# A change to a kernel

A Trainium2 kernel in Tile. Each change is traced through the code before it is run; then its result is given, and at the end why.

## The inputs

From the reference program:

~~~python
D_MODEL = 2048
BATCH = 1
SEQ = 256
DEPTH = 2
HEAD_DIM = 128
FOX_HEADS = D_MODEL // (2 * HEAD_DIM)
NSA_HEADS = D_MODEL // (2 * HEAD_DIM)
NSA_GROUP_SIZE = 4
NSA_KV_GROUPS = NSA_HEADS // NSA_GROUP_SIZE
FOX_W = FOX_HEADS * HEAD_DIM
NSA_W = NSA_HEADS * HEAD_DIM
NSA_KV_W = NSA_KV_GROUPS * HEAD_DIM
ROPE_DIM = HEAD_DIM // 4
ROPE_THETA = 500000.0
CMP_LEN = 32
CMP_STRIDE = 16
CMP_HIDDEN = 256
SLC_LEN = 64
SLC_TOP = 16
WINDOW = 512
FOX_Q_BLOCK = 128
NSA_Q_BLOCK = 64
FFN_HIDDEN = ((8 * D_MODEL + 3 * 256 - 1) // (3 * 256)) * 256
EPS = 1e-6
NEG_INF = -1e30
FORCE_SCORE = 1e6
IN_SIZES = [FOX_W, FOX_W, FOX_W, FOX_HEADS, NSA_W,
            NSA_KV_W, NSA_KV_W, NSA_KV_W, NSA_KV_W, NSA_KV_W, NSA_KV_W,
            NSA_HEADS * 3, D_MODEL, D_MODEL]
IN_W = sum(IN_SIZES)
kernel_name = "fox_nsa_parallel_hybrid"
_drawn_inputs = setup_inputs
def setup_inputs(seed: int = 0) -> dict:
    key = jax.random.key(seed)
    ks = jax.random.split(key, 24)
    f32 = jnp.float32
    def w(k, shape, fan_in):
        return jax.random.normal(k, shape, f32) * (fan_in ** -0.5)
    def gain(k):
        return 1.0 + 0.02 * jax.random.normal(k, (DEPTH, D_MODEL), f32)
    L = DEPTH
    return {
        "x": jax.random.normal(ks[0], (BATCH, SEQ, D_MODEL), f32),
        "norm_mix_pre": gain(ks[1]),
        "norm_mix_post": gain(ks[2]),
        "norm_ffn_pre": gain(ks[3]),
        "norm_ffn_post": gain(ks[4]),
        "w_in": w(ks[5], (L, D_MODEL, IN_W), D_MODEL),
        "fox_forget_bias": jax.random.uniform(ks[6], (L, FOX_HEADS), f32, 1.0, 4.0),
        "cmp_k_pe": 0.1 * jax.random.normal(ks[7], (L, CMP_LEN, HEAD_DIM), f32),
        "cmp_k_w1": w(ks[8], (L, CMP_LEN * HEAD_DIM, CMP_HIDDEN), CMP_LEN * HEAD_DIM),
        "cmp_k_w2": w(ks[9], (L, CMP_HIDDEN, HEAD_DIM), CMP_HIDDEN),
        "cmp_v_pe": 0.1 * jax.random.normal(ks[10], (L, CMP_LEN, HEAD_DIM), f32),
        "cmp_v_w1": w(ks[11], (L, CMP_LEN * HEAD_DIM, CMP_HIDDEN), CMP_LEN * HEAD_DIM),
        "cmp_v_w2": w(ks[12], (L, CMP_HIDDEN, HEAD_DIM), CMP_HIDDEN),
        "w_up_fox": w(ks[13], (L, FOX_W, D_MODEL), FOX_W),
        "w_up_nsa": w(ks[14], (L, NSA_W, D_MODEL), NSA_W),
        "w_out": w(ks[15], (L, D_MODEL, D_MODEL), D_MODEL),
        "w_ffn_gate": w(ks[16], (L, D_MODEL, FFN_HIDDEN), D_MODEL),
        "w_ffn_up": w(ks[17], (L, D_MODEL, FFN_HIDDEN), D_MODEL),
        "w_ffn_down": w(ks[18], (L, FFN_HIDDEN, D_MODEL), FFN_HIDDEN),
    }
def setup_inputs(seed=0):
    import zlib
    import numpy as np
    out = dict(_drawn_inputs(seed))
    spreads = {}
    factors = {'norm_ffn_post': 3.556, 'cmp_k_pe': 4.977}
    for name, (base, spread) in spreads.items():
        noise = np.random.default_rng([zlib.crc32(name.encode()), seed]).standard_normal(out[name].shape)
        drawn = base * np.exp(spread * noise) if base else spread * noise
        out[name] = __import__('jax').numpy.asarray(drawn.astype(out[name].dtype))
    for name, factor in factors.items():
        out[name] = (out[name] * factor).astype(out[name].dtype)
    return out
~~~

## The kernel

This version passes the check below. Parts that the changes do not touch are left out, as marked.

~~~python
import math
from collections import deque
from contextlib import ExitStack
import numpy as np
import concourse.bass as bass
import concourse.tile as tile
from concourse import mybir
from concourse._compat import with_exitstack
F32 = mybir.dt.float32
F32R = mybir.dt.float32r
BF16 = mybir.dt.bfloat16
I32 = mybir.dt.int32
AF = mybir.ActivationFunctionType
OP = mybir.AluOpType
AX = mybir.AxisListType
DEPTH, SEQ, DM = 2, 256, 2048
HD = 128
FH, NH, NG, HG = 8, 8, 2, 4
FOXW = FH * HD
FFN = 5632
IN_W = 9760
ROPE = 32
CL, CS, CHID = 32, 16, 256
NC = (SEQ - CL) // CS + 1
THETA = 500000.0
EPS = 1e-6
NEG = -1e30
SCALE = HD ** -0.5
C_FQ, C_FK, C_FV, C_FF = 0, 1024, 2048, 3072
C_NQ, C_NKC, C_NVC, C_NKS, C_NVS, C_NKW, C_NVW = 3080, 4104, 4360, 4616, 4872, 5128, 5384
C_NG, C_GF, C_GN = 5640, 5664, 7712
KT = DM // 128
FFN_PARTS = ((0, 5), (5, 11))
SEVEN = 2
SLOTS = 37
RAWS = 5
IDLE = (10, 1)
LAG = (3, 4)
SKEW = 6
KEPT = (1, 1)
ROOM_OUT = 10
REST = 2
ROOM_MIX = 16
ROOM_DOWN = 9
def host_consts():
    parts, at = [], {}
    pos = 0
    def put(name, a):
        nonlocal pos
        full = np.zeros((128, a.shape[1]), np.float32)
        full[: a.shape[0]] = a
        at[name] = (pos, a.shape[0], a.shape[1])
        parts.append(full)
        pos += a.shape[1]
    f = np.float32
    i = np.arange(128)
# ... lines 57 to 60 left out
    def table(p):
        ang = p.astype(f)[:, None] * inv[None, :]
        c, s = np.cos(ang).astype(f), np.sin(ang).astype(f)
        return np.concatenate([c, c], 1), np.concatenate([-s, s], 1)
# ... lines 65 to 85 left out
CONSTS, AT = host_consts()
@with_exitstack
def trunk(ctx: ExitStack, tc: tile.TileContext, I: dict, consts: bass.AP, out: bass.AP):
    nc = tc.nc
    cp = ctx.enter_context(tc.tile_pool(name="cp", bufs=1))
    sp = ctx.enter_context(tc.tile_pool(name="sp", bufs=2))
    rp = ctx.enter_context(tc.tile_pool(name="rp", bufs=RAWS))
    S = ctx.enter_context(tc.tile_pool(name="S", bufs=SLOTS))
    banks = [ctx.enter_context(tc.tile_pool(name=f"b{i}", bufs=1, space=bass.MemoryType.PSUM)) for i in range(8)]
    dp = ctx.enter_context(tc.tile_pool(name="dp", bufs=1, space=bass.MemoryType.DRAM))
    ctx.enter_context(tc.manual_schedule())
    act, dve, pool, pe = nc.scalar, nc.vector, nc.gpsimd, nc.tensor
    def slot(shape, dt, name):
        return S.tile(shape, dt, tag="s", name=name)
    stage = {}
    def open_stage(name):
        stage["guard"] = tc.tile_pool(name=name, bufs=2, side="right")
        stage["pool"] = stage["guard"].__enter__()
    def close_stage():
        stage.pop("guard").__exit__(None, None, None)
        del stage["pool"]
    def small(shape, dt, name, bufs=2):
        return sp.tile(shape, dt, tag=name, name=name, bufs=bufs)
    def staged(shape, dt, name, bufs=2):
        return stage["pool"].tile(shape, dt, tag=name, name=name, bufs=bufs)
    use = {"main": deque(range(4)), "side": deque(range(4, 8))}
    def bank(i, name):
        return banks[i].tile([128, 512], F32, tag="b", name=name)
    def next_bank(kind, name):
        i = use[kind].popleft()
        use[kind].append(i)
        return bank(i, name)
    def main_ps(name):
        return next_bank("main", name)
    def side_ps(name):
        return next_bank("side", name)
    def f32(ap):
        return ap.bitcast(F32)
    def copy(eng, o, i, scale=None):
        if eng is act:
            act.activation(o, i, AF.Copy, scale=1.0 if scale is None else scale)
        elif scale is None:
            dve.tensor_copy(o, i)
        else:
            dve.tensor_scalar(o, i, scale, None, op0=OP.mult)
    def split(hi, lo, src, scale=None):
        copy(act, hi, src, scale)
        if scale is None:
            dve.tensor_tensor(lo, src, f32(hi), op=OP.subtract)
        else:
            dve.scalar_tensor_tensor(lo, src, scale, f32(hi), op0=OP.mult, op1=OP.subtract)
    x_in = I["x"][0]
    def load_x(src, xs):
        for t in range(2):
            for i in range(2):
                nc.sync.dma_start(xs[t][i], src[t * 128:(t + 1) * 128, i * 1024:(i + 1) * 1024])
        return xs
    def x_tiles(t):
        return [slot([128, 1024], F32, f"x{t}{i}") for i in range(2)]
    gp = slot([128, 2, 128], F32, "gp")
    gst, pst = gp[:64, 0], gp[:, 1]
    ct = cp.tile([128, consts.shape[1]], F32, name="ct")
    junk = cp.tile([128, 512], BF16, name="junk")
    warm = cp.tile([128, 2], F32, name="warm")
    dve.memset(junk, 0.0)
    dve.memset(warm[:, 0:1], -0.5)
    def load_gains(k):
        v = I[("norm_mix_pre", "norm_ffn_pre")[k]]
        nc.scalar.dma_start(gst[k * 32:(k + 1) * 32, :], v.rearrange("l (k p) -> (l k) p", p=128))
    nc.sync.dma_start(ct[:, 0:128], consts[:, 0:128])
    load_gains(0)
    copy(act, warm[:, 1:2], warm[:, 0:1])
    def cst(name):
        o, r, n = AT[name]
        return ct[:r, o:o + n]
    ident, tri = cst("ident"), cst("tri")
    ones = tri[:, 127:128].to_broadcast([128, 128])
    fb = cp.tile([128, DEPTH, 8], F32, name="fb")
    identb = cp.tile([128, 128], BF16, name="identb")
    masks = cp.tile([128, 288], BF16, name="masks")
    rows = cst("rows")
    def late_gen():
        nc.scalar.dma_start(ct[:, 128:], consts[:, 128:])
        load_gains(1)
        for k, nm in enumerate(("cmp_k_pe", "cmp_v_pe")):
            nc.scalar.dma_start(pst[k * 64:(k + 1) * 64, :], I[nm].rearrange("l p d -> (l p) d"))
# ... lines 172 to 174 left out
        for _ in range(6):
# ... lines 176 to 184 left out
    gT = cp.tile([128, 64], F32, name="gT")
    peT = cp.tile([128, 128], F32, name="peT")
    units = []
    def stream(w, k0, nk, c0, n, per=2):
        ids = []
        for k in range(k0, k0 + nk, per):
            ids.append(len(units))
            units.append({"src": (w, k, c0), "per": per, "n": n})
        return ids
    st = {"raw": 0, "split": 0, "steps": None, "next": 2, "alive": 0, "seen": 0, "calls": 0}
    def emit_raw(i):
        u = units[i]
        (w, k, c0), per, n = u["src"], u["per"], u["n"]
        t = rp.tile([128, 1024], F32, tag="raw", name="raw")
        u["raw"] = t[:, :per * n].rearrange("p (k n) -> p k n", k=per)
        nc.sync.dma_start(u["raw"], w[k * 128:(k + per) * 128, c0:c0 + n].rearrange("(k p) n -> p k n", p=128))
    def split_sums(g, u):
        def parts(src):
            hi, lo = slot([128, 2, 512], F32R, "wh"), slot([128, 2, 512], F32R, "wl")
            copy(act, hi, src)
            return hi, lo
        def low(hi, lo, src):
            dve.tensor_tensor(lo, src, f32(hi), op=OP.subtract)
        rg, ru = g.pop("raw"), u.pop("raw")
        gh, gl = parts(rg)
        q = (slot if g.get("own") else staged)([128, 2, 512], F32R, "wq")
        copy(act, q[:, 0], ru[:, 1])
        low(gh, gl, rg)
# ... lines 213 to 221 left out
        low(yh, yl, rg)
        g["right"] = [(h[:, i], l[:, i]) for h, l, i in
                      ((gh, gl, 0), (gh, gl, 1), (q[:, 0:1], q[:, 1:2], 0), (yh, yl, 1),
                       (xh, xl, 0), (yh, yl, 0), (xh, xl, 1))]
    def split_unit(i):
        u = units[i]
        while st["raw"] < min(i + RAWS, len(units)):
            emit_raw(st["raw"])
            st["raw"] += 1
        if "block" in u:
            yield from split_sums(u, units[u["block"]])
            return
        hi = slot([128, u["per"], u["n"]], F32R, "wh")
        lo = slot([128, u["per"], u["n"]], F32R, "wl")
        split(hi, lo, u.pop("raw"))
        u["hi"], u["lo"] = hi, lo
    room = {"ahead": 4, "slots": 16, "slow": False}
    def budget(units_alive, ahead=4):
        room["slots"], room["ahead"] = 2 * units_alive, ahead
    def advance():
        if st["steps"] is None:
            st["steps"] = split_unit(st["split"])
        st["alive"] += st["next"]
        try:
            st["next"] = next(st["steps"])
        except StopIteration:
            st["split"] += 2 if "block" in units[st["split"]] else 1
            st["steps"], st["next"] = None, 3 if st["split"] < len(units) and units[st["split"]].get("own") else 2
    def ensure(i):
        st["seen"] = max(st["seen"], i + 1)
        until = min(st["seen"] + room["ahead"], len(units))
        st["calls"] += 1
        if room["slow"] and st["calls"] % 2:
            until = 0
        late = st["split"] <= i
        while st["split"] <= i:
            advance()
        for _ in range(2 - late if st["split"] < 24 else 1 - late):
            if st["split"] < until and st["alive"] + st["next"] <= room["slots"]:
                advance()
    def finish(i):
        u = units[i]
        st["alive"] -= 0 if u.get("second") else 7 if u.get("own") else 6 if "block" in u else 2
        units[i]["hi"] = units[i]["lo"] = units[i]["right"] = None
    side = deque()
    waiting = deque()
    width = {"n": 2}
    def step(g):
        try:
            next(g)
            return True
        except StopIteration:
            return False
    def pump(n=1):
        for _ in range(n):
            while len(side) < width["n"] and waiting:
                side.append(waiting.popleft())
            if not side:
                return
            g = side.popleft()
            if step(g):
                side.append(g)
    def drain():
        while side or waiting:
            pump()
    class Once:
        def __init__(self, g):
            self.g, self.have, self.over = g, set(), False
        def __iter__(self):
            return self
        def __next__(self):
            try:
                self.have.update((next(self.g) or "").split())
            except StopIteration:
                self.over = True
                raise
        def need(self, key):
            while str(key) not in self.have and not self.over:
                step(self)
    def part(ids, ps, lhs, u, j, t, n, before=None):
# ... lines 302 to 313 left out
    def first_part(ps, lhs, u):
        hi, lo = units[u]["hi"], units[u]["lo"]
        n = units[u]["n"]
        for k in range(2):
            for i in range(2):
                pe.matmul(ps[0][:, :n], lhs(0, k)[i], hi[:, k, :], start=k == 0 and i == 0, stop=False)
        for k in range(2):
            pe.matmul(ps[0][:, :n], lhs(0, k)[0], lo[:, k, :], start=False, stop=False)
    def chunk(ids, lhs, evac, before=None, skew=0, head=0, on_t0=None, beside=None,
              after=None):
        n = units[ids[0]]["n"]
        ps = [main_ps(f"acc{t}") for t in range(2)]
        groups, j = [], 0
        while j < len(ids):
            size = head if j == 0 and head else skew if skew and j == len(ids) - skew else 1
            groups.append(range(j, j + size))
            j += size
        for gi, g in enumerate(groups):
            for t in range(2):
                for j in g:
                    ensure(ids[j])
                    if ids[j] == 0 and t == 0:
                        first_part(ps, lhs, 0)
                    else:
                        part(ids, ps, lhs, ids[j], j, t, n, before)
                    if t:
                        finish(ids[j])
                        if beside is not None:
                            step(beside)
                        if after is not None:
                            after(j)
                    pump()
                if gi == len(groups) - 1:
                    evac(t, ps[t][:, :n])
                    if t == 0 and on_t0 is not None:
                        on_t0()
    def product(ps, left, right, first, last):
        (ah, al), (bh, bl) = left, right
        pe.matmul(ps, ah, bh, start=first, stop=False)
        pe.matmul(ps, ah, bl, start=False, stop=False)
        pe.matmul(ps, al, bh, start=False, stop=last)
    def square_chunk(pairs, lhs, sums, between, evac, before=None, together=True, load=None,
                     skew=0, on_t0=None, lead=0):
        use["side"] = deque([7, 6] if lead else [7])
        at = {1: 6, 5: 1, 6: 0, 7: 7, 2: 4, 4: 5, 3: 3, 8: 2} if lead else {1: 2, 5: 0, 6: 1, 7: 6, 2: 4, 4: 5, 3: 3}
        ps = {}
        begun, last = set(), len(pairs) - 1
        def acc(f):
            if f not in ps:
                ps[f] = bank(at[f], f"acc{f}")
            return ps[f]
# ... lines 365 to 388 left out
        def pair_steps(ps_):
            return [(p, i, t) for p in ps_ for i in range(2) for t in range(2)]
# ... lines 391 to 416 left out
        at[8] = 2
# ... lines 418 to 421 left out
    def transpose4(dst, srcs):
        for j, s in enumerate(srcs):
            pe.transpose(dst[:, j * 128:(j + 1) * 128], s, ident)
    def rstd_of(ss, name, scaled=False):
        a = small([128, 8], F32, "nw", 4)
        r = small([128, 2], F32, name, 4)
# ... lines 428 to 439 left out
    def rope(x, heads, cos, sin, rows=128):
        h = ROPE // 2
        ta = small([128, 8, ROPE], F32, "ropea", 1)
        tb = small([128, 8, ROPE], F32, "ropeb", 1)
        a, b = ta[:rows, :heads], tb[:rows, :heads]
        pool.tensor_tensor(a, x[:, :, 0:ROPE], cos[:, None, :].to_broadcast([rows, heads, ROPE]), op=OP.mult)
        pool.tensor_tensor(b[:, :, 0:h], x[:, :, h:ROPE],
                           sin[:, None, 0:h].to_broadcast([rows, heads, h]), op=OP.mult)
        pool.tensor_tensor(b[:, :, h:ROPE], x[:, :, 0:h],
                           sin[:, None, h:ROPE].to_broadcast([rows, heads, h]), op=OP.mult)
        pool.tensor_tensor(x[:, :, 0:ROPE], a, b, op=OP.add)
    def to_aT(aT, t, c, x, gcol, spread=False, quick=False):
# ... lines 452 to 460 left out
        src = [tps[j // size][:, j % size * 128:(j % size + 1) * 128] for j in range(4)]
# ... lines 462 to 465 left out
        aT[t][c] = a
    def start_gen(t, xs, aT, rs, gcol):
        ss = small([128, 4], F32, "ss", 4)
        def rows(c):
            return xs[t][c // 2][:, (c % 2) * 512:(c % 2) * 512 + 512]
# ... lines 471 to 480 left out
    def quarters(v):
        return [[i[:, k:k + 512] for i in v[t] for k in (0, 512)] for t in range(2)]
    def turn_gen(t, ys, ssy, xs, aT, rs, gcol, keep, prompt):
        ry = rstd_of(ssy, "ry")
        if not prompt:
            yield "ry"
        ss = small([128, 4], F32, "ss", 4)
        x = quarters(xs)[t]
        def add(c):
            dve.scalar_tensor_tensor(x[c], ys[t][c], ry[:, 0:1], x[c], op0=OP.mult, op1=OP.add)
        add(0)
        add(1)
        for _ in range(LAG[t]):
            yield "add"
        for c in range(4):
            if c < 2:
                add(c + 2)
            to_aT(aT, t, c, x[c], gcol)
            act.activation(junk, x[c], AF.Square, accum_out=ss[:, c:c + 1])
            yield str(c)
        for i in range(2):
            nc.sync.dma_start(keep[t * 128:(t + 1) * 128, i * 1024:(i + 1) * 1024], xs[t][i])
        for _ in range(KEPT[t]):
            yield "kept"
        rs[t] = rstd_of(ss, "rs", True)
        yield "rs"
    def end_gen(t, ys, ssy, xs):
        ry = rstd_of(ssy, "ry")
        x = quarters(xs)[t]
        def store(queue, c):
            queue.dma_start(out[0, t * 128:(t + 1) * 128, c * 512:(c + 1) * 512], x[c])
# ... lines 512 to 518 left out
        yield "end"
    def sum_evac(ys, ssy, gb, c, partial, place):
        v = slice((c % 2) * 512, (c % 2) * 512 + 512)
        def go(t, p):
            y = ys[t][c]
            if partial:
                dve.tensor_tensor(y, p, y, op=OP.add)
                p = y
            act.activation(junk, p, AF.Square, accum_out=ssy[t][:, c:c + 1])
            ys[t][c] = place(t) or y
            def times_gain():
                dve.tensor_tensor(ys[t][c], p, gb[c // 2][:, v], op=OP.mult)
            return times_gain
        return go
    def gather(ps, y, hu, partial):
        add = lambda o, a, b: dve.tensor_tensor(o, a, b, op=OP.add)
        if not partial:
            copy(act, y[0][0], ps[1])
            add(hu[:, 0], ps[6], y[0][0])
            add(y[1][0], ps[7], hu[:, 0])
            add(y[0][1], ps[5], hu[:, 0])
            add(y[1][1], ps[5], y[1][0])
            return
        copy(act, hu[:, 0], ps[1])
        add(y[0][0], ps[1], y[0][0])
        add(hu[:, 1], ps[6], hu[:, 0])
        add(hu[:, 0], ps[7], hu[:, 1])
        add(hu[:, 1], ps[5], hu[:, 1])
        add(y[1][0], y[1][0], hu[:, 0])
        add(hu[:, 0], ps[5], hu[:, 0])
        add(y[0][1], y[0][1], hu[:, 1])
        add(y[1][1], y[1][1], hu[:, 0])
    def gain_rows(v, gb):
        for i in range(2):
            nc.sync.dma_start(gb[i], bass.AP(tensor=v.tensor, offset=v.offset + i * 1024,
                                             ap=[[0, 128], [1, 1024]]))
        return gb
    def softmax(dst, src, nm, sm):
        act.activation(dst, src, AF.Exp, bias=nm, accum_out=sm)
    def pv(o, v, p, first, last):
        (vh, vl), (ph, pl) = v, p
        pe.matmul(o, vh, ph, start=first, stop=False)
        pe.matmul(o, vh, pl, start=False, stop=False)
        pe.matmul(o, vl, ph, start=False, stop=last)
    def qk(o, q, k, more):
        (qh, ql), (kh, kl) = q, k
        pe.matmul(o, qh, kh, start=True, stop=False)
        pe.matmul(o, qh, kl, start=False, stop=False)
        pe.matmul(o, ql, kh, start=False, stop=not more)
    def store_o(oT, h, o):
        if h % 2 == 0:
            oT[h // 2] = slot([128, 2, 2, 256], F32R, "oT")
        t = oT[h // 2]
        split(t[:, h % 2, 0, :], t[:, h % 2, 1, :], o[:, :256])
    def fox_head(L, h):
# ... lines 574 to 594 left out
        P = slot([128, 384], F32, "P")
# ... lines 596 to 604 left out
        PT = slot([128, 2, 384], F32R, "PT")
# ... lines 606 to 615 left out
    def nsa_scores(L, h, q):
# ... lines 617 to 631 left out
        P = slot([128, 800], F32, "nP")
# ... lines 633 to 635 left out
        for t, b, src, at, n in pieces:
# ... lines 637 to 642 left out
        for t, b, src, at, n in pieces:
            dve.tensor_scalar(P[:, at:at + n], P[:, at:at + n], nm[:, 3, t, b:b + 1], None, op0=OP.mult)
        return P
    def nsa_pair(L, h, rest):
        nq, nv, vc, oT = L["nq"], L["nv"], L["vc"], L["onsa"]
        g = h // HG
        for _ in range(rest):
# ... lines 650 to 656 left out
        P = []
# ... lines 658 to 663 left out
        PA = []
# ... lines 665 to 673 left out
        for j, (p, at) in enumerate([(p, at) for p in P for at in (768, 784)]):
            pe.transpose(tc_[:NC, j * 128:(j + 1) * 128], p[:, at:at + NC], ident)
        PB, PC = slot([128, 2, 512], F32R, "PB"), slot([128, 2, 512], F32R, "PC")
# ... lines 677 to 703 left out
        src = bass.AP(tensor=tp.tensor, offset=tp.offset,
                      ap=[list(tp.ap[0]), [1, CL], [256, NG], [CS, NC]])
# ... lines 706 to 748 left out
        for _ in range(4):
# ... lines 750 to 791 left out
    def gates_gen(L, l):
# ... lines 793 to 810 left out
        for _ in range(4):
# ... lines 812 to 816 left out
        C = staged([128, 2, 256], F32R, "C", 1)
# ... lines 818 to 825 left out
        yield
    def squares(left, right, k0, nk, own=False, skew=0, lead=0):
        ks = range(k0, k0 + nk, 2)
        pairs = [[None, None] for k in ks]
# ... lines 830 to 832 left out
        for p, i in order:
            w, col = (left, right)[i]
            pairs[p][i] = stream(w, ks[p], 2, col, 512)[0]
        for g, u in pairs[lead:lead + SEVEN]:
            units[g].update(block=u, own=own)
            units[u]["second"] = True
        return pairs
    def plan(l):
        w = I["w_in"][l]
        P = {}
# ... lines 843 to 859 left out
        w = I["w_out"][l]
        P["out"] = [squares((w, 0), (w, 512), 0, KT, True, 0, 2),
                    [stream(w, 0, KT, 512 * c, 512) for c in (2, 3)]]
        P["ffn"], P["down"] = [], []
        for c0, c1 in FFN_PARTS:
            for c in range(c0, c1):
                if c < 2:
                    a = stream(I["w_ffn_gate"][l], 0, KT, 512 * c, 512)
                    P["ffn"].append((a, stream(I["w_ffn_up"][l], 0, KT, 512 * c, 512)))
                    continue
                P["ffn"].append(squares((I["w_ffn_gate"][l], 512 * c), (I["w_ffn_up"][l], 512 * c), 0, KT))
            w, k0, nk = I["w_ffn_down"][l], 4 * c0, 4 * (c1 - c0)
            P["down"].append([squares((w, 1024 * i), (w, 1024 * i + 512), k0, nk, False, SKEW * i if c0 else 0) for i in range(2)])
# ... lines 873 to 875 left out
    def run_layer(l, P, aT, rs, turns, x_src, x_mid, x_next):
        def lhs_a(t, kt):
            a = aT[t][kt // 4]
            return a[:, kt % 4, 0, :], a[:, kt % 4, 1, :]
        def wait_a(t, kt):
            turns[t].need(kt // 4)
            if t and kt == 4:
                budget(8)
            if l == 0 and kt % 4 == 2 and kt < 12:
                turns[t].need(kt // 4 + 1)
        open_stage(f"mix{l}")
        L = {"bl": {}, "ch": {}, "onsa": {}, "ofox": {}, "ps": {}}
        L["kT"] = [staged([128, 2, 528], F32R, "kT") for g in range(NG)]
        nq = L["nq"] = [slot([128, 1024], F32, f"nq{t}") for t in range(2)]
        L["kcvc"] = slot([128, 2, 512], F32, "kcvc")
        L["kskw"] = slot([128, 2, 512], F32, "kskw")
        nv = L["nv"] = [slot([128, 2, 512], F32R, f"nv{t}") for t in range(2)]
        sg = L["sg"] = staged([128, 2, 32], F32, "sg")
        def nsa_evac(c):
            lo, hi = C_FF + 432 * c, C_FF + 432 * (c + 1)
            def go(t, p):
                turns[t].need("rs")
                eng = act if t == 0 else dve
                r = rs[t][:, 0:1]
                for nm, at, n in segs:
                    a, b = max(at, lo), min(at + n, hi)
                    if a >= b:
                        continue
                    src, o = p[:, a - lo:b - lo], slice(a - at, b - at)
                    if nm == "ff":
                        copy(eng, sg[:, t, 0:8][:, o], src, r)
                    elif nm == "ng":
                        copy(eng, sg[:, t, 8:32][:, o], src, r)
                    elif nm == "nq":
                        copy(eng, nq[t][:, o], src, rs[t][:, 1:2])
                    elif nm == "kc":
                        copy(eng, L["kcvc"][:, t, o], src, r)
                    elif nm in ("ks", "kw"):
                        k = 0 if nm == "ks" else 256
                        copy(eng, L["kskw"][:, t, k + o.start:k + o.stop], src, r)
                    else:
                        k = 0 if nm == "vs" else 256
                        o = slice(k + o.start, k + o.stop)
                        split(nv[t][:, 0, o], nv[t][:, 1, o], src, r)
            return go
        width["n"] = 2
        for i, (c, ids) in enumerate(P["nsa"]):
# ... lines 923 to 931 left out
            if i == 1:
                L["w2"] = staged([128, 2, 2, 128], F32, "w2", 1)
                for k, nm in enumerate(("cmp_k_w2", "cmp_v_w2")):
                    nc.scalar.dma_start(L["w2"][:, k], I[nm][l].rearrange("(k p) n -> p k n", p=128))
# ... lines 936 to 948 left out
        def fox_evac(c):
            o = slice((c % 2) * 512, (c % 2) * 512 + 512)
            def go(t, p):
                eng = act if t == 0 else dve
                if c < 2:
                    copy(eng, fq[t][:, o], p, rs[t][:, 1:2])
                elif c < 4:
                    copy(eng, fk[t][:, o], p, rs[t][:, 0:1])
                else:
                    v = fv[t][c - 4] = slot([128, 2, 512], F32R, "fv")
                    split(v[:, 0, :], v[:, 1, :], p, rs[t][:, 0:1])
            return go
# ... lines 961 to 972 left out
        def lhs_o(oT):
            def go(t, kt):
                o = oT[kt // 2][:, kt % 2]
                return o[:, 0, t * 128:(t + 1) * 128], o[:, 1, t * 128:(t + 1) * 128]
            return go
        def mix_gen(t, c, rest=0):
            for _ in range(rest):
                yield
            m = mix[t][c // 2][:, (c % 2) * 512:(c % 2) * 512 + 512]
            tp = side_ps("mT")
            transpose4(tp, [m[:, j * 128:(j + 1) * 128] for j in range(4)])
            a = slot([128, 4, 2, 128], F32R, "mixT")
            split(a[:, :, 0, :], a[:, :, 1, :], tp.rearrange("p (k t) -> p k t", k=4))
            mixT[t][c] = a
            yield "made"
        sums = {}
        def left_gen(c, rows, home):
            n = 2 * SEVEN
            full = slot([128, 2, n, 128], F32, "full")
            for t in range(2):
                a = rows[t][c]
                dve.tensor_tensor(full[:, t], f32(a[:, :n, 0, :]), f32(a[:, :n, 1, :]), op=OP.add)
                yield
            v = full.rearrange("p t (q k) n -> p t q k n", k=2)
            a11, a12, a21, a22 = v[:, 0, :, 0], v[:, 0, :, 1], v[:, 1, :, 0], v[:, 1, :, 1]
            sm = slot([128, 4, SEVEN, 128], F32, "sm")
            dve.tensor_tensor(sm[:, 0], a21, a22, op=OP.add)
            dve.tensor_tensor(sm[:, 1], sm[:, 0], a11, op=OP.subtract)
            yield
            dve.tensor_tensor(sm[:, 2], a11, a21, op=OP.subtract)
            dve.tensor_tensor(sm[:, 3], a12, sm[:, 1], op=OP.subtract)
            yield
            hi, lo = home([128, 4, SEVEN, 128], F32R, "smh"), home([128, 4, SEVEN, 128], F32R, "sml")
            split(hi, lo, sm)
            sums["hi"], sums["lo"] = hi, lo
            yield
        def left_sums(c, rows, home):
            for _ in left_gen(c, rows, home):
                pass
        def lhs_s(f, p):
            i = (5, 6, 7, 3).index(f)
            return sums["hi"][:, i, p, :], sums["lo"][:, i, p, :]
        for nm in ("n", "f"):
            if nm == "f":
                budget(8)
            for c in range(4):
                ga, ua = P[nm][c]
                sgc = [None, None]
                def gate_evac(t, p):
                    sgc[t] = staged([128, 512], F32, "sgc")
                    act.activation(sgc[t], p, AF.Sigmoid, scale=rs[t][:, 0:1])
                def up_evac(t, p):
                    m = mix[t][c // 2][:, (c % 2) * 512:(c % 2) * 512 + 512]
                    if nm == "n":
                        dve.tensor_tensor(m, p, sgc[t], op=OP.mult)
                    else:
                        dve.tensor_tensor(sgc[t], p, sgc[t], op=OP.mult)
                        dve.tensor_tensor(m, m, sgc[t], op=OP.add)
                chunk(ga, lhs_a, gate_evac)
                if nm == "f" and c == 3:
                    room["slots"], room["ahead"] = ROOM_MIX, 5
                if c == 0:
                    drain()
                    if nm == "n":
                        for h in range(FH):
                            waiting.append(fox_head(L, h))
                chunk(ua, lhs_o(L["onsa"] if nm == "n" else L["ofox"]), up_evac)
                if nm == "f":
                    made = [Once(mix_gen(t, c, REST * (c == 3))) for t in range(2)]
                    waiting.extend(made)
                    if c == 2:
                        lefts = Once(left_gen(1, mixT, slot))
                        waiting.append(lefts)
        close_stage()
        xs, gb = [None, None], [None, None]
        def load_gains(v, home):
            def go():
                gb[:] = [home([128, 1024], F32, "gb") for i in range(2)]
                gain_rows(v, gb)
            return go
        def load_rows(src, home):
            def go():
                xs[:] = [[home([128, 1024], F32, "x") for i in range(2)], x_tiles(1)]
                load_x(src, xs)
            return go
        def lhs_m(t, kt):
            a = mixT[t][kt // 4]
            return a[:, kt % 4, 0, :], a[:, kt % 4, 1, :]
        def wait_m(t, kt):
            if kt == 12:
                made[t].need("made")
        def y_rows():
            return [[slot([128, 1024], F32, f"yg{t}{i}") for i in range(2)] for t in range(2)]
        def tail(couples, lhs, yg, partial, wait, gen, loads, xs, gb, last=False, lead=0):
            ys = quarters(yg)
            ssy = [small([128, 4], F32, "ssy", 4) for t in range(2)]
            turns = [None, None]
            def turn(t):
                while left:
                    left.popleft()()
                turns[t] = Once(gen(t, ys, ssy[t], xs))
                waiting.append(turns[t])
                step(turns[t])
                room["slow"] = t == 0
            left, z = deque(), []
            def place(c):
                def of(t):
                    if last and t and c:
                        return bank((7, 6, 1)[c - 1], "yb")
                    if c == 3 and partial:
                        if not t:
                            z.append(slot([128, 2, 512], F32, "z"))
                        return z[0][:, t]
                return of
            for i in range(2):
                pieces = (2 * i, 2 * i + 1)
                if i:
                    room["ahead"] = 11
                if len(couples[i]) == 2:
                    if loads[i] is not None:
                        loads[i]()
                    for c in pieces:
                        ev = sum_evac(ys, ssy, gb, c, False, place(c))
                        chunk(couples[i][c % 2], lhs, lambda t, p: ev(t, p)(), skew=8 if c == 3 else 0,
                              before=None if c else wait, on_t0=(lambda: turn(0)) if c == 3 else None)
                        if not c:
                            drain()
                    continue
                def between(ps):
                    hu = (staged if partial else slot)([128, 2, 512], F32, "hu", *[1] * partial)
                    gather(ps, [ys[t][2 * i:2 * i + 2] for t in range(2)], hu, partial)
                ev2 = [sum_evac(ys, ssy, gb, c, True, place(c)) for c in pieces]
                def sums_of(t, right, p):
                    left.append(ev2[right](t, p))
                    if len(left) > 1:
                        left.popleft()()
                square_chunk(couples[i], lhs, lhs_s, between, sums_of, None if i else wait, False, loads[i],
                             *((SKEW, lambda: turn(0)) if i else (0, None, lead)))
                if not i:
                    left.popleft()()
                    drain()
            turn(1)
            turns[0].need("kept")
            return turns
        budget(ROOM_OUT, 8)
        aT2, rs2 = [[None] * 4, [None] * 4], [None, None]
        g2 = (2 + l) * 16
        lefts.need("end")
        def load_late():
            load_rows(x_src, slot)()
            room["slots"] = 19
        turns2 = tail(P["out"], lhs_m, y_rows(), False, wait_m,
                      lambda t, ys, ss, xs: turn_gen(t, ys, ss, xs, aT2, rs2, g2, x_mid, False),
                      (load_gains(I["norm_mix_post"][l], slot), load_late), xs, gb, lead=2)
        xs, gb = [None, None], [None, None]
        def lhs_a2(t, kt):
            a = aT2[t][kt // 4]
            return a[:, kt % 4, 0, :], a[:, kt % 4, 1, :]
        def wait_a2(t, kt):
            turns2[t].need(kt // 4)
        hT = [[None] * 11, [None] * 11]
        made = [None, None]
        open_stage(f"ffn{l}")
        late = []
        def h_gen(t, c, hb):
            tp = side_ps("hT")
            transpose4(tp, [hb[:, t, j * 128:(j + 1) * 128] for j in range(4)])
            a = slot([128, 4, 2, 128], F32R, "hT")
            split(a[:, :, 0, :], a[:, :, 1, :], tp.rearrange("p (k t) -> p k t", k=4))
            hT[t][c] = a
            yield "made"
        def made_of(c, hb):
            for t in range(2):
                made[t] = Once(h_gen(t, c, hb))
                late.append(made[t])
        def hand_on():
            waiting.extend(late)
            late.clear()
        rest = [None, None]
        p2 = [None, None]
        def powers(t):
            p2[t], rest[t] = staged([128, 1], F32, "p2"), staged([128, 1], F32, "rest")
            r = rs2[t][:, 0:1].bitcast(I32)
            dve.tensor_scalar(p2[t].bitcast(I32), r, 0x7F800000, None, op0=OP.bitwise_and)
            dve.tensor_scalar(rest[t].bitcast(I32), r, 0x007FFFFF, 0x3F800000, op0=OP.bitwise_and, op1=OP.bitwise_or)
        def spread():
            for _ in range(6):
                yield
            tp = side_ps("rb")
            for t in range(2):
                pe.transpose(tp[:, t * 128:(t + 1) * 128], p2[t].to_broadcast([128, 128]), ident)
            sums["rb"] = staged([128, 2, 128], F32, "rb", 1)
            dve.tensor_copy(sums["rb"], tp[:, 0:256].rearrange("p (t n) -> p t n", t=2))
            yield "rb"
        def alike(have, j):
            if j < 4 or j % 2:
                return
            have.need("rb")
            rb = sums["rb"]
            for c, t in [(c, t) for c in range(j // 2 - 1 if j > 4 else 0, j // 2) for t in range(2)]:
                a = aT2[t][c].rearrange("p k s n -> p (k s) n")
                dve.tensor_tensor(a, f32(a), rb[:, t:t + 1, :].to_broadcast([128, 8, 128]), op=OP.mult)
        def one(shape, dt, name):
            return staged(shape, dt, name, 1)
        (a0, a1), (b0, b1) = FFN_PARTS
        def ffn(c):
            hb = staged([128, 2, 512], F32, "hb")
            c0, c1 = FFN_PARTS[c >= b0]
            if c >= 2:
                room["slots"] = SLOTS - 9 - (4 if c0 else 0) - 2 * (c - c0)
            if c < 2:
                ga, ua = P["ffn"][c]
                scale = rest if c else rs2
                def gate_evac(t, p):
                    if c == 0:
                        turns2[t].need("rs")
                        powers(t)
                    act.activation(hb[:, t], p, AF.Silu, scale=scale[t][:, 0:1])
                def up_evac(t, p):
                    dve.scalar_tensor_tensor(hb[:, t], p, scale[t][:, 0:1], hb[:, t], op0=OP.mult, op1=OP.mult)
                if c:
                    chunk(ga, lhs_a2, gate_evac)
                    left_sums(0, aT2, one)
                    chunk(ua, lhs_a2, up_evac)
                else:
                    chunk(ga, lhs_a2, gate_evac, before=wait_a2, head=8)
                    drain()
                    budget(8, 8)
                    have = Once(spread())
                    waiting.append(have)
                    chunk(ua, lhs_a2, up_evac, after=lambda j: alike(have, j))
                    alike(have, 8)
                made_of(c, hb)
                if c == 0:
                    hand_on()
                return
            hu = staged([128, 2, 512], F32, "hu", 1)
            def between(ps):
                copy(act, hb[:, 0], ps[1])
                dve.tensor_tensor(hu[:, 1], ps[6], hb[:, 0], op=OP.add)
                dve.tensor_tensor(hb[:, 1], ps[7], hu[:, 1], op=OP.add)
                dve.tensor_tensor(hu[:, 0], ps[5], hu[:, 1], op=OP.add)
                dve.tensor_tensor(hu[:, 1], ps[5], hb[:, 1], op=OP.add)
                hand_on()
                if c == c1 - 1:
                    left_sums(c0, hT, one)
            def evac(t, right, p):
                o = (hu if right else hb)[:, t]
                dve.tensor_tensor(o, p, o, op=OP.add)
                if right:
                    dve.scalar_tensor_tensor(hb[:, t], o, rest[t][:, 0:1], hb[:, t], op0=OP.mult, op1=OP.mult)
                else:
                    act.activation(o, o, AF.Silu, scale=rest[t][:, 0:1])
            square_chunk(P["ffn"][c], lhs_a2, lhs_s, between, evac, together=c not in (b0, b1 - 1))
            made_of(c, hb)
        def lhs_h(c0):
            def go(t, kt):
                a = hT[t][c0 + kt // 4]
                return a[:, kt % 4, 0, :], a[:, kt % 4, 1, :]
            return go
        def wait_h(c0, c1):
            def go(t, kt):
                if kt == 4 * (c1 - c0 - 1):
                    made[t].need("made")
            return go
        for c in range(a0, a1):
            ffn(c)
        hand_on()
        yg = y_rows()
        for i in range(2):
            def cols(t, right):
                return yg[t][i][:, 512 * right:512 * right + 512]
            def between(ps):
                gather(ps, [[cols(t, right) for right in range(2)] for t in range(2)],
                       staged([128, 2, 512], F32, "hu", 1), False)
                if i:
                    left_sums(0, aT2, one)
            def evac(t, right, p):
                dve.tensor_tensor(cols(t, right), p, cols(t, right), op=OP.add)
            room["slots"] = 14 if i else 16
            square_chunk(P["down"][0][i], lhs_h(a0), lhs_s, between, evac, None if i else wait_h(a0, a1), False)
        drain()
        for c in range(b0, b1):
            ffn(c)
        hand_on()
        def free(tag):
            return lambda shape, dt, name: staged(shape, dt, tag)
        loads = load_gains(I["norm_ffn_post"][l], free("hb")), load_rows(x_mid, free("wq"))
        budget(ROOM_DOWN, 8)
        if l + 1 < DEPTH:
            aT3, rs3 = [[None] * 4, [None] * 4], [None, None]
            g3 = (l + 1) * 16
            turns3 = tail(P["down"][1], lhs_h(b0), yg, True, wait_h(b0, b1),
                          lambda t, ys, ss, xs: turn_gen(t, ys, ss, xs, aT3, rs3, g3, x_next, True),
                          loads, xs, gb)
            close_stage()
            return aT3, rs3, turns3
        tail(P["down"][1], lhs_h(b0), yg, True, wait_h(b0, b1), end_gen, loads, xs, gb, True)
        drain()
        close_stage()
# ... lines 1273 to 1275 left out
    def load_first(t, c):
        o = (c % 2) * 512
        nc.sync.dma_start(x_first[t][c // 2][:, o:o + 512], x_in[t * 128:(t + 1) * 128, c * 512:(c + 1) * 512])
    def load_raw():
        emit_raw(st["raw"])
        st["raw"] += 1
# ... lines 1282 to 1287 left out
    def idle(n):
        for _ in range(n):
            pe.matmul(zeros, junk[:, 0:128], junk, start=True, stop=True)
    idle(IDLE[0])
    def gains():
        pe.transpose(zeros[:, 0:32], gst[:32], ident[:32, :32])
        dve.tensor_copy(gT[:, 0:32], zeros[:, 0:32])
        idle(IDLE[1])
    aT, rs = [[None] * 4, [None] * 4], [None, None]
    turns = [Once(start_gen(t, x_first, aT, rs, 0)) for t in range(2)]
    waiting.extend(turns)
    waiting.append(late_gen())
    x_keep = [dp.tile([SEQ, DM], F32, name=f"xk{i}") for i in range(3)]
    src = x_in
    for l in range(DEPTH):
        aT, rs, turns = run_layer(l, plans[l], aT, rs, turns, src, x_keep[2 * l], x_keep[1] if l == 0 else None)
        src = x_keep[1]
_INS = ["x", "norm_mix_pre", "norm_mix_post", "norm_ffn_pre", "norm_ffn_post", "w_in", "fox_forget_bias",
        "cmp_k_pe", "cmp_k_w1", "cmp_k_w2", "cmp_v_pe", "cmp_v_w1", "cmp_v_w2",
        "w_up_fox", "w_up_nsa", "w_out", "w_ffn_gate", "w_ffn_up", "w_ffn_down"]
def kernel(**inputs):
# ... lines 1309 to 1312 left out
    for name in _INS:
        a = np.ascontiguousarray(inputs[name])
        arrays[f"in_{name}"] = a
        aps[name] = nc.dram_tensor(f"in_{name}", a.shape, mybir.dt.from_np(a.dtype), kind="ExternalInput").ap()
    arrays["consts"] = CONSTS
    consts = nc.dram_tensor("consts", CONSTS.shape, F32, kind="ExternalInput").ap()
    out = nc.dram_tensor("out", (1, SEQ, DM), F32, kind="ExternalOutput").ap()
# ... lines 1320 to 1324 left out
~~~

## The check

Each version is built for the chip and then run in the instruction-level simulator with its race detector on. The run must end, and the outputs must be finite and agree with the reference within bounds. A version can fail by a data race, a semaphore race, a deadlock, NaN or inf, wrong values, a read of memory that it has not written, or a refusal by the build. The simulator fills memory that was never written with NaN and refuses most reads of bytes that still belong to an earlier tile. Tile gives a tile its slot at its first write; tiles of one tag take their slots in the order in which the code first writes them, while other ready work may be reordered; a deadlock over slots is found when the kernel is built.

## Change 1, to the kernel above

~~~diff
--- before.py
+++ after.py
@@ -39,6 +39,7 @@
 SKEW = 6
 KEPT = (1, 1)
 ROOM_OUT = 10
+ROOM_LATE = 22
 REST = 2
 ROOM_MIX = 16
 ROOM_DOWN = 9
@@ -1044,15 +1045,24 @@
                         lefts = Once(left_gen(1, mixT, slot))
                         waiting.append(lefts)
         close_stage()
+        open_stage(f"ffn{l}")
+        def one(shape, dt, name):
+            return staged(shape, dt, name, 1)
+        def tagged(tag, bufs=2):
+            return lambda shape, dt, name: staged(shape, dt, tag, bufs)
+        due = deque()
+        def settle():
+            while due:
+                due.popleft()()
         xs, gb = [None, None], [None, None]
         def load_gains(v, home):
             def go():
                 gb[:] = [home([128, 1024], F32, "gb") for i in range(2)]
                 gain_rows(v, gb)
             return go
-        def load_rows(src, home):
+        def load_rows(src, home, home1=slot):
             def go():
-                xs[:] = [[home([128, 1024], F32, "x") for i in range(2)], x_tiles(1)]
+                xs[:] = [[h([128, 1024], F32, "x") for i in range(2)] for h in (home, home1)]
                 load_x(src, xs)
             return go
         def lhs_m(t, kt):
@@ -1099,7 +1109,8 @@
                             drain()
                     continue
                 def between(ps):
-                    hu = (staged if partial else slot)([128, 2, 512], F32, "hu", *[1] * partial)
+                    settle()
+                    hu = one([128, 2, 512], F32, "hu")
                     gather(ps, [ys[t][2 * i:2 * i + 2] for t in range(2)], hu, partial)
                 ev2 = [sum_evac(ys, ssy, gb, c, True, place(c)) for c in pieces]
                 def sums_of(t, right, p):
@@ -1119,11 +1130,11 @@
         g2 = (2 + l) * 16
         lefts.need("end")
         def load_late():
-            load_rows(x_src, slot)()
-            room["slots"] = 19
+            load_rows(x_src, tagged("wq"))()
+            room["slots"] = ROOM_LATE
         turns2 = tail(P["out"], lhs_m, y_rows(), False, wait_m,
-                      lambda t, ys, ss, xs: turn_gen(t, ys, ss, xs, aT2, rs2, g2, x_mid, False),
-                      (load_gains(I["norm_mix_post"][l], slot), load_late), xs, gb, lead=2)
+                      lambda t, ys, ss, xs: turn_gen(t, ys, ss, xs, aT2, rs2, g2, x_mid, True),
+                      (load_gains(I["norm_mix_post"][l], tagged("hb")), load_late), xs, gb, lead=2)
         xs, gb = [None, None], [None, None]
         def lhs_a2(t, kt):
             a = aT2[t][kt // 4]
@@ -1132,18 +1143,19 @@
             turns2[t].need(kt // 4)
         hT = [[None] * 11, [None] * 11]
         made = [None, None]
-        open_stage(f"ffn{l}")
         late = []
-        def h_gen(t, c, hb):
+        def h_gen(t, c, hb, rest):
+            for _ in range(rest):
+                yield
             tp = side_ps("hT")
             transpose4(tp, [hb[:, t, j * 128:(j + 1) * 128] for j in range(4)])
             a = slot([128, 4, 2, 128], F32R, "hT")
             split(a[:, :, 0, :], a[:, :, 1, :], tp.rearrange("p (k t) -> p k t", k=4))
             hT[t][c] = a
             yield "made"
-        def made_of(c, hb):
+        def made_of(c, hb, rest=0):
             for t in range(2):
-                made[t] = Once(h_gen(t, c, hb))
+                made[t] = Once(h_gen(t, c, hb, rest))
                 late.append(made[t])
         def hand_on():
             waiting.extend(late)
@@ -1172,8 +1184,6 @@
             for c, t in [(c, t) for c in range(j // 2 - 1 if j > 4 else 0, j // 2) for t in range(2)]:
                 a = aT2[t][c].rearrange("p k s n -> p (k s) n")
                 dve.tensor_tensor(a, f32(a), rb[:, t:t + 1, :].to_broadcast([128, 8, 128]), op=OP.mult)
-        def one(shape, dt, name):
-            return staged(shape, dt, name, 1)
         (a0, a1), (b0, b1) = FFN_PARTS
         def ffn(c):
             hb = staged([128, 2, 512], F32, "hb")
@@ -1202,12 +1212,13 @@
                     waiting.append(have)
                     chunk(ua, lhs_a2, up_evac, after=lambda j: alike(have, j))
                     alike(have, 8)
-                made_of(c, hb)
+                made_of(c, hb, 0 if c else 3)
                 if c == 0:
                     hand_on()
                 return
             hu = staged([128, 2, 512], F32, "hu", 1)
             def between(ps):
+                settle()
                 copy(act, hb[:, 0], ps[1])
                 dve.tensor_tensor(hu[:, 1], ps[6], hb[:, 0], op=OP.add)
                 dve.tensor_tensor(hb[:, 1], ps[7], hu[:, 1], op=OP.add)
@@ -1219,11 +1230,12 @@
             def evac(t, right, p):
                 o = (hu if right else hb)[:, t]
                 dve.tensor_tensor(o, p, o, op=OP.add)
-                if right:
-                    dve.scalar_tensor_tensor(hb[:, t], o, rest[t][:, 0:1], hb[:, t], op0=OP.mult, op1=OP.mult)
-                else:
+                if not right:
                     act.activation(o, o, AF.Silu, scale=rest[t][:, 0:1])
+            def hidden(t):
+                dve.scalar_tensor_tensor(hb[:, t], hu[:, t], rest[t][:, 0:1], hb[:, t], op0=OP.mult, op1=OP.mult)
             square_chunk(P["ffn"][c], lhs_a2, lhs_s, between, evac, together=c not in (b0, b1 - 1))
+            due.extend([lambda: hidden(0), lambda: hidden(1)])
             made_of(c, hb)
         def lhs_h(c0):
             def go(t, kt):
@@ -1243,6 +1255,7 @@
             def cols(t, right):
                 return yg[t][i][:, 512 * right:512 * right + 512]
             def between(ps):
+                settle()
                 gather(ps, [[cols(t, right) for right in range(2)] for t in range(2)],
                        staged([128, 2, 512], F32, "hu", 1), False)
                 if i:
@@ -1255,9 +1268,7 @@
         for c in range(b0, b1):
             ffn(c)
         hand_on()
-        def free(tag):
-            return lambda shape, dt, name: staged(shape, dt, tag)
-        loads = load_gains(I["norm_ffn_post"][l], free("hb")), load_rows(x_mid, free("wq"))
+        loads = load_gains(I["norm_ffn_post"][l], tagged("hb")), load_rows(x_mid, tagged("wq"))
         budget(ROOM_DOWN, 8)
         if l + 1 < DEPTH:
             aT3, rs3 = [[None] * 4, [None] * 4], [None, None]
~~~

### Trace

1. Hunks in order.
- `ROOM_LATE = 22` is a new limit for `room["slots"]`.
- `open_stage(f"ffn{l}")` moves from after the `out` tail to directly after the mix stage closes. `one` moves up, `tagged` replaces `free`, and `due`/`settle` are new.
- `load_rows` gains `home1=slot`, and the x rows of t=0 and t=1 take their homes from the two arguments.
- The tail's `between` calls `settle()` and takes `hu` from stage tag "hu" with one buffer, where the `out` tail used a slot.
- In the `out` tail, gains go to tag "hb", x of t=0 goes to tag "wq", and `prompt` becomes True.
- `h_gen`/`made_of` get `rest`, which is 3 for c=0.
- In `ffn`, the last multiply into `hb` leaves `evac` and becomes `hidden(t)`, queued in `due`. `settle()` opens three `between` functions.

2. New names. `one`, `tagged`, `due` and `settle` are defined before `tail` in the same `run_layer`. `staged` needs `stage["pool"]`, which the moved `open_stage` supplies. The parameter `rest` of `h_gen` and `made_of` hides the list only inside those functions, while `hidden` belongs to `ffn` and reads the list `rest`, filled by `powers` at c=0. These resolve.

3. Is the deferred multiply legal? `hidden` is a VectorE `scalar_tensor_tensor` with `hu[:, t]` and `hb[:, t]` in SBUF, both starting at partition 0, plus a [128,1] scalar in SBUF. Both inputs start in one quadrant, so the cross-quadrant hang in the Trainium skill's page "VectorE: DVE Perf Modes" does not arise. The output equals the in1 range exactly, as before.

4. Run `ffn` at c=2, 3 and 4. At c=2, `due` is empty in `between`. The evacs leave silu(gate) in `hb` and the complete up sum in `hu`, then two lambdas are queued. At c=3, `between` runs `settle()` first, so both multiplies read the old `hu` and write the old `hb`. Next come `copy(act, hb[:, 0], ps[1])` into the other "hb" buffer and the first write of the new `hu`, which takes the single "hu" buffer after its last reader. Then `hand_on()` releases c=2's `h_gen`. The multiply precedes the transposes in code order, and the lambdas hold the tiles of their own call. c=4 repeats this.

5. The ends of the parts differ. After c=4 the code says `hand_on()`, and only then `square_chunk(P["down"][0][0], ...)`, whose `between` settles. After c=10 the order is the same, with the tail's `between`. Could a `pump()` inside `square_chunk` before `between` run `h_gen(t, 4, hb)` and transpose `hb` without the up factor? That would give finite wrong values. The body of `square_chunk` is left out, so whether it pumps in its seven-product phase is not printed.

6. What is printed about that order: `SEVEN = 2`, and `squares` marks `pairs[lead:lead+2]` as blocks, which for `down` means kt 0 to 3. `gather` reads products 1, 5, 6 and 7, whose sums come from those blocks, and the later pairs are added by evac. So `between` stands after kt 3. `wait_h` forces "made" only at kt = 4*(5-0-1) = 16 in the first part and 4*(11-5-1) = 20 in the second. The forced path therefore meets `settle` first. Only an early unforced pump could break the order, and no printed line shows one. The point stays as a risk.

7. Does anything remain in `due`? c=4's pair is settled at `down` i=0, and c=10's pair at the tail's first `between`. `due` is new for each layer and empty in the `out` tail. No multiply is lost.

8. Tag "hb" in the `out` tail. The two `gb` tiles fill its two buffers. The last reader of `gb[1]` is the c=3 `times_gain`, called immediately through `ev(t, p)()`. `ffn(0)` writes its `hb` in the gate evac, after the tail. After c=10, `gb` again needs both "hb" buffers and so waits for `h_gen` of c=10. When `load` is called inside `square_chunk` is left out. The new accessor `hidden` must precede those transposes in any correct order, so it adds no later release of its own.

9. Tag "wq" in the `out` tail. `P["out"]` is built with own=True, so its `split_sums` takes `q` from slots, and x of t=0 can hold both "wq" buffers. The next staged `q` belongs to `ffn` c=2, 32 plain units later (two chunks of gate and up, 8 units each). With ahead at most 11, the x rows have been added, squared and stored by then. `tagged("wq")` gives [128,1024] F32, 4096 bytes, equal to [128,2,512] F32R.

10. Slots when ROOM_LATE applies: `mixT` 8, `yg` 4, x of t=1 2, units 22, total 36 of 37. The former count was 8+4+4+2+19 = 37. The block sums' tiles are last read in i=0, before `load_late`. After the turn, `aT2` 8, x 2, `yg` 4 at most and units 22 again make 36. `aT2[0]` takes the places of `mixT[0]`, whose last t=0 use precedes `turn(0)`. No over-subscription appears.

11. Stage lifetime. Opening ffn after `close_stage()` lets `gb` and `hu` use former mix-stage addresses earlier. `sgc` is last read before the close. Later `mix_gen` calls read `mix`, whose allocation is left out, so nothing printed puts it in that stage. The tags and shapes of the ffn stage are unchanged, so its size does not grow.

12. `prompt=True` drops one yield, so `add(0)` and `add(1)` issue in `step(turns[t])`. `ys` of that t is complete there, because `on_t0` follows `evac(0)`, and `turn(1)` follows the chunk. Both x rows were loaded by `load_late`.

13. `rest=3` for c=0 delays its transposes by three pumps within chunk c=1, which pumps after each part. `hb` of c=0 is needed back only at c=2's `between`. The delay closes.

14. Weighing. Slot counts, tags and operand rules hold on the printed lines. The riskiest access is `h_gen` reading `hb` of c=4 or c=10 after `hand_on()`. The printed order that covers it is `settle()` opening `between`, ahead of `wait_h` at kt 16 or 20. An unseen early pump would give wrong values. The forecast is a pass, with that as the main doubt.

Verdict before the run: it passes the check (chance of passing: 64 in 100).

### Result

The version passed the check.

## Why change 1 passed

A near version deadlocked:

~~~text
DeadlockException: Deadlock detected!
Tile hu_7187 (needed by I-7268, InstTensorTensor from kernel.py::1219) is waiting for a slot of tag 'hu' (without tag= or offset=, a tile's tag is its name) of pool 'ffn0' (bufs=1); all of that tag's slots are held by hu_6840.
Tile raw_7285 (needed by I-7286, InstDMACopy from kernel.py::201) is waiting for a slot of tag 'raw' (without tag= or offset=, a tile's tag is its name) of pool 'rp' (bufs=5); all of that tag's slots are held by raw_7201, raw_7214, raw_7252, raw_7261, raw_7272.
If the tiles on a line above must be live at the same time, raise bufs= for their tag or give some of them another tag.
[cut]
~~~

From that version to this one (the hunks that bear on the fault; 3 others are left out):

~~~diff
--- before.py
+++ after.py
@@ -1051,4 +1051,8 @@
         def tagged(tag, bufs=2):
             return lambda shape, dt, name: staged(shape, dt, tag, bufs)
+        due = deque()
+        def settle():
+            while due:
+                due.popleft()()
         xs, gb = [None, None], [None, None]
         def load_gains(v, home):
@@ -1140,7 +1145,5 @@
         made = [None, None]
         late = []
-        def h_gen(t, c, hb, first, rest):
-            if first is not None:
-                first(t)
+        def h_gen(t, c, hb, rest):
             for _ in range(rest):
                 yield
@@ -1151,7 +1154,7 @@
             hT[t][c] = a
             yield "made"
-        def made_of(c, hb, first=None, rest=0):
+        def made_of(c, hb, rest=0):
             for t in range(2):
-                made[t] = Once(h_gen(t, c, hb, first, rest))
+                made[t] = Once(h_gen(t, c, hb, rest))
                 late.append(made[t])
         def hand_on():
@@ -1216,4 +1219,5 @@
             hu = staged([128, 2, 512], F32, "hu", 1)
             def between(ps):
+                settle()
                 copy(act, hb[:, 0], ps[1])
                 dve.tensor_tensor(hu[:, 1], ps[6], hb[:, 0], op=OP.add)
@@ -1232,5 +1236,6 @@
                 dve.scalar_tensor_tensor(hb[:, t], hu[:, t], rest[t][:, 0:1], hb[:, t], op0=OP.mult, op1=OP.mult)
             square_chunk(P["ffn"][c], lhs_a2, lhs_s, between, evac, together=c not in (b0, b1 - 1))
-            made_of(c, hb, hidden, 1)
+            due.extend([lambda: hidden(0), lambda: hidden(1)])
+            made_of(c, hb)
         def lhs_h(c0):
             def go(t, kt):
~~~

The easiest place to break is the handover of the single "hu" buffer in `ffn`. `hidden(t)` still reads chunk c's `hu` after its `square_chunk`, while chunk c+1's `between` first writes a new `hu` of a tag with one buffer. `settle()` opens that `between`, so both old reads are issued before `dve.tensor_tensor(hu[:, 1], ps[6], hb[:, 0], op=OP.add)`, and `hand_on()` comes after them.

The near version passed `hidden` to `h_gen` as `first`, in `made_of(c, hb, hidden, 1)`. Those generators reach `waiting` only through `hand_on()`, which stands below the new `hu` writes in the same `between`. The old tile's last readers were thus issued after the write that needed its slot. The diff header places `kernel.py::1219` on exactly that `dve.tensor_tensor(hu[:, 1], ...)`, so hu_7187 waits for the slot held by hu_6840. The chunks are likely c=3 and c=2. The five held raw tiles likely follow from the stall.

The deciding rule comes from code and message: with one buffer, under `manual_schedule`, every reader of the old tile on the engine of the next tile's first write must be issued before that write. The kernel's `tc.manual_schedule()` keeps VectorE's instructions in the order written, so a later read there cannot overtake the waiting write. Before the change, `evac` did the multiply itself, ahead of the next chunk.

On a chip. No chip run of this version is shown, and a pass in the simulator leaves that open.

The trace in hindsight. The forecast was right. Step 4 decided it: `settle()` reads the old `hu` first and the new one "takes the single "hu" buffer after its last reader". It did not name the slot deadlock that the reverse order makes, and step 14 ranked the `hb` transposes as the riskiest access instead. Step 13 miscounts: `pump` steps one generator per call, so with the two generators taking turns (`width["n"] = 2`) three yields in each delay the transposes by about six pumps, not three; its conclusion stands. Steps 5, 6 and 8 rested on the left-out body of `square_chunk`. The pass settles, in the simulator, the doubt of steps 5 and 6 about an early pump transposing `hb` without its up factor, and step 10's slot totals of 36 as enough to build.

To carry over. When a read of a one-buffer tile is deferred into a queue or generator, find where that work is issued and check that it comes before the next tile's first write on the same engine, not after the call that releases the generator.
